# A change to a kernel

A Trainium2 kernel in Tile for eight cores. Each change is traced through the code before it is run; then its result is given, and at the end why.

## The inputs

From the reference program:

~~~python
D_MODEL = 1024
BATCH = 1
SEQ = 1024
DEPTH = 1
HEAD_DIM = 64
DSA_HEADS = 8
DIFF_HEADS = 4
DIFF_DIM = 64
IDX_HEADS = 8
IDX_DIM = 64
TOPK_MAX = 256
D_FF = 4 * D_MODEL
ROPE_THETA = 10000.0
EPS = 1e-6
Q_BLOCK = 128
NEG = -1e30
DSA_W = DSA_HEADS * HEAD_DIM
DIFF_W = DIFF_HEADS * 2 * DIFF_DIM
MIX_W = DSA_W + DIFF_W
IN_SIZES = (DSA_W, DSA_W, DSA_W,
            IDX_HEADS * IDX_DIM, IDX_DIM, IDX_HEADS,
            DIFF_W, DIFF_W, DIFF_W)
IN_COLS = int(sum(IN_SIZES))
SPLIT_POINTS = tuple(int(v) for v in np.cumsum(IN_SIZES)[:-1])
kernel_name = "hybrid_dsa_diffattn_sandwich_block"
f32 = jnp.float32
_drawn_inputs = setup_float32
def setup_float32(seed: int = 0) -> dict:
    key = jax.random.key(0)
    ks = jax.random.split(key, 16)
    nrm = jax.random.normal
    x = nrm(ks[0], (BATCH, SEQ, D_MODEL), f32)
    w_in = nrm(ks[1], (DEPTH, D_MODEL, IN_COLS), f32) * D_MODEL ** -0.5
    w_out = nrm(ks[2], (DEPTH, MIX_W, D_MODEL), f32) * MIX_W ** -0.5
    w_up = nrm(ks[3], (DEPTH, D_MODEL, D_FF), f32) * D_MODEL ** -0.5
    w_down = nrm(ks[4], (DEPTH, D_FF, D_MODEL), f32) * D_FF ** -0.5
    g_pre_mix = 1.0 + 0.02 * nrm(ks[5], (DEPTH, D_MODEL), f32)
    g_post_mix = 1.0 + 0.02 * nrm(ks[6], (DEPTH, D_MODEL), f32)
    g_pre_mlp = 1.0 + 0.02 * nrm(ks[7], (DEPTH, D_MODEL), f32)
    g_post_mlp = 1.0 + 0.02 * nrm(ks[8], (DEPTH, D_MODEL), f32)
    g_diff_sub = 1.0 + 0.02 * nrm(ks[9], (DEPTH, 2 * DIFF_DIM), f32)
    lambda_q1 = 0.1 * nrm(ks[10], (DEPTH, DIFF_DIM), f32)
    lambda_k1 = 0.1 * nrm(ks[11], (DEPTH, DIFF_DIM), f32)
    lambda_q2 = 0.1 * nrm(ks[12], (DEPTH, DIFF_DIM), f32)
    lambda_k2 = 0.1 * nrm(ks[13], (DEPTH, DIFF_DIM), f32)
    return {"x": x, "w_in": w_in, "w_out": w_out, "w_up": w_up, "w_down": w_down,
            "g_pre_mix": g_pre_mix, "g_post_mix": g_post_mix,
            "g_pre_mlp": g_pre_mlp, "g_post_mlp": g_post_mlp,
            "g_diff_sub": g_diff_sub,
            "lambda_q1": lambda_q1, "lambda_k1": lambda_k1,
            "lambda_q2": lambda_q2, "lambda_k2": lambda_k2}
def setup_float32(seed=0):
    import zlib
    import numpy as np
    out = dict(_drawn_inputs(seed))
    spreads = {}
    factors = {'g_post_mix': 3.651,
     'g_pre_mlp': 13.243,
     'g_post_mlp': 19.133,
     'g_diff_sub': 3.414,
     'lambda_q1': 8.0,
     'lambda_q2': 2.841}
    for name, (base, spread) in spreads.items():
        noise = np.random.default_rng([zlib.crc32(name.encode()), seed]).standard_normal(out[name].shape)
        drawn = base * np.exp(spread * noise) if base else spread * noise
        out[name] = __import__('jax').numpy.asarray(drawn.astype(out[name].dtype))
    for name, factor in factors.items():
        out[name] = (out[name] * factor).astype(out[name].dtype)
    return out
def setup_inputs():
    return {k: jnp.asarray(v).astype(jnp.bfloat16) for k, v in setup_float32(0).items()}
~~~

## The kernel

This version passes the check below.

~~~python
import math
import ml_dtypes
import numpy as np
import concourse.bass as bass
import concourse.tile as tile
from concourse import mybir
BF = mybir.dt.bfloat16
F32 = mybir.dt.float32
ALU = mybir.AluOpType
ACTF = mybir.ActivationFunctionType
AX = mybir.AxisListType
S = 1024
D = 1024
OQA, OKA, OVA, OQI, OKI, OWI, OQD, OKD, OVD = 0, 512, 1024, 1536, 2048, 2112, 2120, 2632, 3144
TOPK = 256
NROUND = 8
SAFE = (60.0 * 8.0) ** 2
EPS = 1e-6
BIGM = 1e30
GROUPS = [list(range(8))]
def input_shard_spec():
    return {}
def _consts():
    bf = ml_dtypes.bfloat16
    inv = 1.0 / (10000.0 ** (np.arange(0, 64, 2, dtype=np.float32) / 64))
    ang = np.arange(S, dtype=np.float32)[:, None] * inv[None, :]
    cos, sin = np.cos(ang), np.sin(ang)
    cs = np.stack([np.tile(cos, (1, 4)), np.tile(sin, (1, 4))], 1)
    csn = np.concatenate([cos, cos, -sin, sin], 1)
    rot = np.zeros((128, 128), np.float32)
    for b in range(2):
        for d in range(32):
            rot[64 * b + d, 64 * b + d + 32] = -1.0
            rot[64 * b + d + 32, 64 * b + d] = 1.0
    pos = np.arange(128)[None, :] * 8 + np.arange(8)[:, None]
    caus = np.where(np.arange(S)[None, None, :] <= pos[:, :, None], 0.0, -BIGM)
    cs_k = cs.reshape(8, 128, 2, 128).transpose(1, 0, 2, 3)
    cs_o = csn.reshape(128, 8, 128).transpose(1, 0, 2)
    idn = np.stack([np.eye(128), rot.T], 1)
    c = {"csk": cs_k, "cso": cs_o, "caus": caus, "idn": idn}
    return {k: np.ascontiguousarray(v).astype(bf) for k, v in c.items()}
def kernel(tc: tile.TileContext, ins: dict, outs: list) -> None:
    nc = tc.nc
    out = outs[0]
    C = {k: nc.inline_tensor(v, name=k + "_const") for k, v in _consts().items()}
    pid = nc.partition_id()
    x = ins["x"][0]
    w_in = ins["w_in"][0].rearrange("(k p) c -> p k c", p=128)
    w_out = ins["w_out"][0].rearrange("(k p) c -> p k c", p=128)
    w_up = ins["w_up"][0].rearrange("(k p) c -> p k c", p=128)
    w_down = ins["w_down"][0].rearrange("(k p) c -> p k c", p=128)
    ld = nc.sync.dma_start
    lda = nc.scalar.dma_start
    ldp = nc.gpsimd.dma_start
    V, A, P, G = nc.vector, nc.scalar, nc.tensor, nc.gpsimd
    from contextlib import ExitStack
    es = ExitStack()
    with es:
        cst = es.enter_context(tc.sbuf_pool(name="cst", bufs=1))
        big = es.enter_context(tc.sbuf_pool(name="big", bufs=1))
        ps = es.enter_context(tc.psum_pool(name="ps", bufs=1))
        KB = 1024
        def T(name, shape, dt, kb):
            return big.tile(shape, dt, name=name, offset=int(kb * KB))
        def psA(name, dt=F32, n=1024):
            return ps.tile([128, n], dt, name=name, tag="A", bufs=2)
        def after(inst, prev):
            tc.add_manual_dep(inst.ins, prev.ins.name, mybir.DependencyInfo(mybir.DependencyClass.NoSync, mybir.DependencyReason.DATA), reason="order")
        def psB(name, dt=F32, n=512):
            return ps.tile([128, n], dt, name=name, tag="B", bufs=4)
        idn = cst.tile([128, 2, 128], BF, name="idn")
        ld(out=idn[:], in_=C["idn"][:])
        ident, rotT = idn[:, 0, :], idn[:, 1, :]
        g2 = cst.tile([16, 128], BF, name="g2")
        lda(out=g2[0:8, :], in_=ins["g_pre_mix"][0].rearrange("(k p) -> k p", p=128))
        lda(out=g2[8:16, :], in_=ins["g_pre_mlp"][0].rearrange("(k p) -> k p", p=128))
        xs = [T(f"x{t}", [128, D], BF, 2 * t) for t in range(8)]
        for t in range(8):
            ld(out=xs[t][:], in_=x[128 * t : 128 * t + 128, :])
        wkv = T("wkv", [128, 8, 256], BF, 42)
        for j, off in enumerate((OKA, OKD)):
            ld(out=wkv[:, :, 64 * j : 64 * j + 64], in_=w_in[:, :, bass.ds(pid * 64 + off, 64)])
        csk = T("csk", [128, 8, 2, 128], BF, 64)
        ld(out=csk[:], in_=C["csk"][:])
        widx = T("widx", [128, 8, 584], BF, 32)
        ld(out=widx[:], in_=w_in[:, :, OQI : OQI + 584])
        xo = cst.tile([128, D], BF, name="xo")
        ld(out=xo[:], in_=x.rearrange("(i r) d -> i r d", r=8)[:, bass.ds(pid, 1), :])
        cson = cst.tile([128, 128], BF, name="cson")
        ld(out=cson[:], in_=C["cso"][bass.ds(pid, 1), :, :])
        for j, off in enumerate((OVA, OVD)):
            ld(out=wkv[:, :, 128 + 64 * j : 192 + 64 * j], in_=w_in[:, :, bass.ds(pid * 64 + off, 64)])
        caus = cst.tile([128, S], BF, name="caus")
        ld(out=caus[:], in_=C["caus"][bass.ds(pid, 1), :, :])
        wqs = []
        for a, off in enumerate((OQA, OQD)):
            w = T(f"wq{a}", [128, 8, 512], BF, 112 + 8 * a)
            ld(out=w[:], in_=w_in[:, :, off : off + 512])
            wqs.append(w)
        ones = cst.tile([128, 128], BF, name="ones")
        V.memset(ones[:], 1.0)
        mhalf = cst.tile([128, 8], F32, name="mhalf")
        V.memset(mhalf[:], -0.5)
        def rsqrt(dst, ms):
            G.tensor_tensor(out=dst, in0=ms, in1=mhalf[:, 0 : ms.shape[-1]], op=ALU.pow)
        def rsqrt_eps(dst, ms):
            V.tensor_scalar(out=ms, in0=ms, scalar1=EPS, scalar2=None, op0=ALU.add)
            rsqrt(dst, ms)
        jks = []
        def mean_sq(dst, src, n, w=None):
            w = w or src.shape[-1]
            jk = T(f"junk{len(jks)}", [128, w], BF, 82)
            jks.append(jk)
            return A.activation(out=jk[:], in_=src, func=ACTF.Square, scale=float(n) ** -0.5, accum_out=dst)
        pe_order = ExitStack()
        pe_order.enter_context(tc.manual_schedule(engines={mybir.EngineType.PE}))
        pg = psB("pg", BF)
        P.transpose(out=pg[:, 0:16], in_=g2[:], identity=ident[0:16, 0:16])
        gT = cst.tile([128, 16], F32, name="gT")
        V.tensor_copy(out=gT[:], in_=pg[:, 0:16])
        ssk = cst.tile([128, 8], F32, name="ssk")
        rk = cst.tile([128, 8], F32, name="rk")
        hT = T("hT", [128, 8, S], BF, 16)
        csr = T("csr", [128, 2, S], BF, 84)
        for hf in range(2):
            for j in range(4):
                mean_sq(ssk[:, 4 * hf + j : 4 * hf + j + 1], xs[4 * hf + j][:], D)
            rsqrt_eps(rk[:, 4 * hf : 4 * hf + 4], ssk[:, 4 * hf : 4 * hf + 4])
            for k in range(8):
                pt = psA("pt", BF, 512) if k % 4 == 3 else psB("pt", BF)
                for j in range(4):
                    P.transpose(out=pt[:, 128 * j : 128 * j + 128], in_=xs[4 * hf + j][:, 128 * k : 128 * k + 128], identity=ident)
                dst = hT[:, k, 512 * hf : 512 * hf + 512]
                V.tensor_scalar(out=dst, in0=pt[:], scalar1=gT[:, k : k + 1], scalar2=None, op0=ALU.mult)
        csr_act = [None, None]
        def csr_half(hf):
            dr = T(f"dr{hf}", [128, 4, 128], BF, 92 + hf)
            for j in range(4):
                V.tensor_scalar(out=dr[:, j, :], in0=ident, scalar1=rk[:, 4 * hf + j : 4 * hf + j + 1], scalar2=None, op0=ALU.mult)
            pc = psA("pc")
            for a in range(2):
                for j in range(4):
                    P.matmul(pc[:, 512 * a + 128 * j : 512 * a + 128 * j + 128], lhsT=csk[:, 4 * hf + j, a, :], rhs=dr[:, j, :], start=True, stop=True)
            csr_act[hf] = A.activation(out=csr[:, :, 512 * hf : 512 * hf + 512], in_=pc[:].rearrange("p (a s) -> p a s", a=2), func=ACTF.Copy)
        rix = [0]
        def rope_t(dst, raw_ps, hf):
            i = rix[0] % 3
            rix[0] += 1
            raw = T(f"raw{rix[0]}", [128, 512], BF, 70.5 + 3 * i)
            t1 = T(f"rt1{rix[0]}", [128, 512], BF, 71.5 + 3 * i)
            t2 = T(f"rt2{rix[0]}", [128, 512], BF, 72.5 + 3 * i)
            sl = slice(512 * hf, 512 * hf + 512)
            A.activation(out=raw[:], in_=raw_ps, func=ACTF.Copy)
            def finish():
                rp = psB("rot")
                P.matmul(rp[:], lhsT=rotT, rhs=raw[:], start=True, stop=True)
                V.tensor_tensor(out=t1[:], in0=raw[:], in1=csr[:, 0, sl], op=ALU.mult)
                V.tensor_tensor(out=t2[:], in0=rp[:], in1=csr[:, 1, sl], op=ALU.mult)
                V.tensor_tensor(out=dst, in0=t1[:], in1=t2[:], op=ALU.add)
            return finish
        def gather(dst, src):
            with tc.collective(replica_groups=GROUPS, shared_outs=[dst[:]], sems=1) as cc:
                (recv,) = cc.sems
                inc = cc.remote_dma_broadcast_einops(dst[:], src[:], remote_sem=recv, repeat="R p f -> S p R f")
                cc.wait_inc(recv, inc, acquire=[dst[:]])
        VW = 1042
        kvK = T("kvK", [128, 8, S], BF, 128)
        kvV = T("kvV", [128, 8, VW], BF, 144)
        km = T("km", [128, S], BF, 48)
        vm = T("vm", [128, VW], BF, 68)
        kiT = T("kiT", [128, S], BF, 80)
        wkd = T("wkd", [128, 8, 2, 64], BF, 46)
        def kproj(hf):
            pk = psB("pk")[:]
            for k in range(8):
                P.matmul(pk, lhsT=wkv[:, k, 0:128], rhs=hT[:, k, 512 * hf : 512 * hf + 512], start=(k == 0), stop=(k == 7))
            return rope_t(km[:, 512 * hf : 512 * hf + 512], pk, hf)
        def kiproj(hf):
            pk = psB("pki")[:]
            for k in range(8):
                P.matmul(pk, lhsT=wkd[:, k, :, :].rearrange("p a c -> p (a c)"), rhs=hT[:, k, 512 * hf : 512 * hf + 512], start=(k == 0), stop=(k == 7))
            return rope_t(kiT[:, 512 * hf : 512 * hf + 512], pk, hf)
        fk0 = kproj(0)
        csr_half(0)
        fk1 = kproj(1)
        fk0()
        wkd_copy = G.tensor_copy(out=wkd[:], in_=widx[:, :, 512:576].unsqueeze(2).to_broadcast([128, 8, 2, 64]))
        csr_half(1)
        fk1()
        gather(kvK, km)
        fi0 = kiproj(0)
        fi1 = kiproj(1)
        vmv = vm[:, 0:1040].rearrange("p (t a d) -> p t a d", t=8, a=2)
        G.memset(vm[:], 1.0)
        pv = psA("pv")
        def vproj(t):
            for k in range(8):
                P.matmul(pv[:, 128 * t : 128 * t + 128], lhsT=hT[:, k, 128 * t : 128 * t + 128], rhs=wkv[:, k, 128:256], start=(k == 0), stop=(k == 7))
        def vstore(t):
            A.activation(out=vmv[:, t, :, 0:64], in_=pv[:, 128 * t : 128 * t + 128].rearrange("p (a d) -> p a d", a=2), func=ACTF.Copy, scale=rk[:, t : t + 1])
        hTo = cst.tile([128, 8, 128], BF, name="hTo")
        for kk in range(2):
            pt = psB("pto", BF)
            for j in range(4):
                c = 512 * kk + 128 * j
                P.transpose(out=pt[:, 128 * j : 128 * j + 128], in_=xo[:, c : c + 128], identity=ident)
            V.tensor_tensor(
                out=hTo[:, 4 * kk : 4 * kk + 4, :],
                in0=pt[:].rearrange("p (j s) -> p j s", j=4),
                in1=gT[:, 4 * kk : 4 * kk + 4].unsqueeze(2).to_broadcast([128, 4, 128]),
                op=ALU.mult,
            )
        fi0()
        sso = cst.tile([128, 1], F32, name="sso")
        after(mean_sq(sso[:], xo[:], D), csr_act[1])
        rso = cst.tile([128, 1], F32, name="rso")
        rsqrt_eps(rso[:], sso[:])
        dro = cst.tile([128, 128], BF, name="dro")
        G.tensor_scalar(out=dro[:], in0=ident, scalar1=rso[:], scalar2=None, op0=ALU.mult)
        def rope_n(dst, raw_ps, nm, kb):
            raw = T("rn" + nm, [128, 8, 64], BF, kb)
            t1 = T("rn1" + nm, [128, 8, 64], BF, kb + 1)
            t2 = T("rn2" + nm, [128, 8, 64], BF, kb + 2)
            A.activation(out=raw[:].rearrange("p h d -> p (h d)"), in_=raw_ps, func=ACTF.Copy, scale=rso[:])
            V.tensor_tensor(out=t1[:], in0=raw[:], in1=cson[:, 0:64].unsqueeze(1).to_broadcast([128, 8, 64]), op=ALU.mult)
            for b in range(2):
                V.tensor_tensor(
                    out=t2[:, :, 32 * b : 32 * b + 32],
                    in0=raw[:, :, 32 - 32 * b : 64 - 32 * b],
                    in1=cson[:, 64 + 32 * b : 96 + 32 * b].unsqueeze(1).to_broadcast([128, 8, 32]),
                    op=ALU.mult,
                )
            V.tensor_tensor(out=dst, in0=t1[:], in1=t2[:], op=ALU.add)
        vproj(0)
        vproj(1)
        pq = psB("pqi")
        for k in range(8):
            P.matmul(pq[:], lhsT=hTo[:, k, :], rhs=widx[:, k, 0:512], start=(k == 0), stop=(k == 7))
        qin = T("qin", [128, 8, 64], BF, 55)
        rope_n(qin[:], pq[:], "i", 56)
        pw = psB("pw")
        for k in range(8):
            P.matmul(pw[:, 0:8], lhsT=hTo[:, k, :], rhs=widx[:, k, 576:584], start=(k == 0), stop=(k == 7))
        fi1()
        wix = cst.tile([128, 8], F32, name="wix")
        V.tensor_copy(out=wix[:], in_=pw[:, 0:8])
        dgw = cst.tile([128, 8, 128], BF, name="dgw")
        for h in range(8):
            A.activation(out=dgw[:, h, :], in_=ident, func=ACTF.Copy, scale=wix[:, h : h + 1])
        qn = T("qn", [128, 8, 2, 64], BF, 76.5)
        def qproj(a):
            pq2 = psB("pq2")
            for k in range(8):
                P.matmul(pq2[:], lhsT=hTo[:, k, :], rhs=wqs[a][:, k, :], start=(k == 0), stop=(k == 7))
            rope_n(qn[:, :, a, :], pq2[:], f"q{a}", 70.5 + 3 * a)
        ksq = T("ksq", [128, S], BF, 53)
        G.tensor_tensor(out=ksq[:], in0=km[:], in1=km[:], op=ALU.mult)
        pn = psA("pn")
        for n in range(2):
            P.matmul(pn[:, 512 * n : 512 * n + 512], lhsT=ones[:], rhs=ksq[:, 512 * n : 512 * n + 512], start=True, stop=True)
        V.tensor_reduce(out=vm[:, 1040:1041], in_=pn[:], axis=AX.X, op=ALU.max)
        vproj(2)
        qproj(0)
        vproj(3)
        qiT = cst.tile([128, 4, 128], BF, name="qiT")
        pt = psB("ptqi", BF)
        for m in range(4):
            P.transpose(out=pt[:, 128 * m : 128 * m + 128], in_=qin[:, 2 * m : 2 * m + 2, :].rearrange("p h d -> p (h d)"), identity=ident)
        V.tensor_copy(out=qiT[:].rearrange("p a b -> p (a b)"), in_=pt[:])
        psc = psA("psc")
        def logits(h):
            hp = 64 * (h % 2)
            pls = [psB("pl") for _ in range(2)]
            rl = [T(f"rl{h}_{n}", [128, 512], BF, 88 + 2 * (h % 2) + n) for n in range(2)]
            for n in range(2):
                P.matmul(pls[n][:], lhsT=qiT[hp : hp + 64, h // 2, :], rhs=kiT[hp : hp + 64, 512 * n : 512 * n + 512], start=True, stop=True)
            A.activation(out=rl[0][:], in_=pls[0][:], func=ACTF.Relu)
            V.tensor_scalar(out=rl[1][:], in0=pls[1][:], scalar1=0.0, scalar2=None, op0=ALU.max)
            return rl
        def weigh(h, rl):
            for n in range(2):
                P.matmul(psc[:, 512 * n : 512 * n + 512], lhsT=dgw[:, h, :], rhs=rl[n][:], start=(h == 0), stop=(h == 7))
        rls = [logits(0), logits(1)]
        qproj(1)
        for h in range(8):
            weigh(h, rls[h])
            if h < 6:
                rls.append(logits(h + 2))
        qT = cst.tile([128, 8, 128], BF, name="qT")
        pt = psB("ptq", BF, 1024)
        for r in range(8):
            P.transpose(out=pt[:, 128 * r : 128 * r + 128], in_=qn[:, r, :, :].rearrange("p a d -> p (a d)"), identity=ident)
        A.activation(out=qT[:].rearrange("p a b -> p (a b)"), in_=pt[:], func=ACTF.Copy)
        for t in range(4, 8):
            vproj(t)
        for t in range(8):
            vstore(t)
        gather(kvV, vm)
        amax = cst.tile([128, 1], F32, name="amax")
        V.tensor_reduce(out=amax[:], in_=psc[:], axis=AX.X, op=ALU.max, apply_absolute_value=True)
        bnd = cst.tile([128, 1], F32, name="bnd")
        V.tensor_scalar(out=bnd[:], in0=amax[:], scalar1=1.001, scalar2=1e-20, op0=ALU.mult, op1=ALU.add)
        ibnd = cst.tile([128, 1], F32, name="ibnd")
        V.reciprocal(out=ibnd[:], in_=bnd[:])
        sc = T("sc", [128, S], F32, 0)
        sc_inst = V.scalar_tensor_tensor(out=sc[:], in0=psc[:], scalar=ibnd[:], in1=caus[:], op0=ALU.mult, op1=ALU.add)
        dumpd = T("dumpd", [128, S], BF, 4)
        dumpa = T("dumpa", [128, S], BF, 6)
        step = [2.003 / 3.0 ** (i + 1) for i in range(NROUND + 1)]
        t1 = cst.tile([128, 1], F32, name="t1", bufs=3)
        t2 = cst.tile([128, 1], F32, name="t2", bufs=3)
        V.memset(t1[:], -1.0 + step[0])
        V.memset(t2[:], -1.0 + 2 * step[0])
        def sm(name):
            return cst.tile([128, 1], F32, name=name, bufs=3)
        for i in range(NROUND):
            last = i == NROUND - 1
            nxt = 0.0 if last else step[i + 1]
            ca, cd = sm("ca"), sm("cd")
            sgn = A.activation(out=dumpa[:], in_=sc[:], func=ACTF.Sign, bias=t2[:], scale=-1.0, accum_out=ca[:])
            sign0 = sgn if i == 0 else sign0
            p1, p2 = sm("p1"), sm("p2")
            V.tensor_scalar(out=p1[:], in0=t1[:], scalar1=nxt - step[i], scalar2=None, op0=ALU.add)
            V.tensor_scalar(out=p2[:], in0=t1[:], scalar1=(step[i] if last else 2 * nxt) - step[i], scalar2=None, op0=ALU.add)
            V.tensor_scalar(out=dumpd[:], in0=sc[:], scalar1=t1[:], scalar2=None, op0=ALU.is_ge, op1=ALU.add, accum_out=cd[:])
            q1, q2 = sm("q1"), sm("q2")
            V.tensor_scalar(out=q1[:], in0=cd[:], scalar1=TOPK - 0.5, scalar2=step[i], op0=ALU.is_ge, op1=ALU.mult)
            V.tensor_scalar(out=q2[:], in0=ca[:], scalar1=S - 2.0 * TOPK + 1.0, scalar2=step[i], op0=ALU.is_le, op1=ALU.mult)
            t2n, t1n = sm("t2"), sm("t1")
            V.scalar_tensor_tensor(out=t2n[:], in0=q1[:], scalar=q2[:], in1=p2[:], op0=ALU.add, op1=ALU.add)
            V.scalar_tensor_tensor(out=t1n[:], in0=q1[:], scalar=q2[:], in1=p1[:], op0=ALU.add, op1=ALU.add)
            t1, t2 = t1n, t2n
        lo, hi = t1, t2
        def late(inst):
            after(inst, wkd_copy)
        lmb = cst.tile([128, 4, 64], BF, name="lmb")
        for j, n in enumerate(("lambda_q1", "lambda_k1", "lambda_q2", "lambda_k2")):
            late(ldp(out=lmb[:, j, :], in_=ins[n][0:1, :].to_broadcast([128, 64])))
        gsb = cst.tile([128, 128], BF, name="gsb")
        late(ldp(out=gsb[:], in_=ins["g_diff_sub"][0:1, :].to_broadcast([128, 128])))
        gpm = cst.tile([128, D], BF, name="gpm")
        late(ldp(out=gpm[:], in_=ins["g_post_mix"][0:1, :].to_broadcast([128, D])))
        gpl = cst.tile([128, D], BF, name="gpl")
        late(ldp(out=gpl[:], in_=ins["g_post_mlp"][0:1, :].to_broadcast([128, D])))
        lpr = cst.tile([128, 2, 64], F32, name="lpr")
        G.tensor_tensor(out=lpr[:], in0=lmb[:, 0:4:2, :], in1=lmb[:, 1:4:2, :], op=ALU.mult)
        def later(inst):
            after(inst, sc_inst)
            return inst
        rob = cst.tile([128, 1], BF, name="rob")
        later(V.tensor_copy(out=rob[:], in_=rso[:]))
        rinv = cst.tile([128, 1], F32, name="rinv")
        V.reciprocal(out=rinv[:], in_=rob[:])
        lsm = cst.tile([128, 2], F32, name="lsm")
        later(V.tensor_reduce(out=lsm[:], in_=lpr[:], axis=AX.X, op=ALU.add))
        lex = cst.tile([128, 2], F32, name="lex")
        after(A.activation(out=lex[:], in_=lsm[:], func=ACTF.Exp), sign0)
        lam = cst.tile([128, 1], F32, name="lam")
        lam_init = 0.8 - 0.6 * math.exp(0.0)
        V.scalar_tensor_tensor(out=lam[:], in0=lex[:, 0:1], scalar=lam_init, in1=lex[:, 1:2], op0=ALU.add, op1=ALU.subtract)
        gs8 = cst.tile([128, 128], F32, name="gs8")
        G.tensor_scalar(out=gs8[:], in0=gsb[:], scalar1=1.0 - lam_init, scalar2=None, op0=ALU.mult)
        qsq = T("qsq", [128, 16, 64], BF, 82)
        qn3 = qn[:].rearrange("p r a d -> p (r a) d")
        G.tensor_tensor(out=qsq[:], in0=qn3, in1=qn3, op=ALU.mult)
        qss = T("qss", [128, 16, 32], F32, 94)
        G.tensor_tensor(out=qss[:], in0=qsq[:, :, 0:32], in1=qsq[:, :, 32:64], op=ALU.add)
        w = 16
        while w:
            G.tensor_tensor(out=qss[:, :, 0:w], in0=qss[:, :, 0:w], in1=qss[:, :, w : 2 * w], op=ALU.add)
            w //= 2
        qmx = cst.tile([128, 1], BF, name="qmx")
        V.tensor_reduce(out=qmx[:], in_=qss[:, :, 0], axis=AX.X, op=ALU.max)
        pqm = psB("pqm", BF)
        P.transpose(out=pqm[0:1, 0:128], in_=qmx[:], identity=ident)
        qn2 = cst.tile([1, 1], F32, name="qn2")
        V.tensor_reduce(out=qn2[:], in_=pqm[0:1, 0:128], axis=AX.X, op=ALU.max)
        kn2 = cst.tile([1, 1], F32, name="kn2")
        V.tensor_reduce(out=kn2[:], in_=kvV[0:1, :, 1040], axis=AX.X, op=ALU.max)
        flag = cst.tile([1, 1], mybir.dt.int32, name="flag")
        V.tensor_scalar(out=flag[:], in0=qn2[:], scalar1=kn2[:], scalar2=SAFE, op0=ALU.mult, op1=ALU.is_le)
        mix = cst.tile([128, D], BF, name="mix")
        PT = [T(f"PT{g}", [128, 8, 2, 4, 128], BF, 96 + 16 * g) for g in range(2)]
        for g in range(2):
            for kb in range(1, 8):
                late(G.memset(PT[g][:, kb, :, :, 0 : 16 * kb], 0.0))
        def pv_diff(g):
            accs = [psB("accd") for _ in range(2)]
            for j in range(4):
                h0 = 2 * ((4 * g + j) // 2)
                o0 = 130 * (j % 2)
                for kb in range(8):
                    P.matmul(
                        accs[j // 2][:, o0 : o0 + 130].rearrange("p (a d) -> p a d", a=2),
                        lhsT=PT[g][:, kb, 1, j, :],
                        rhs=kvV[:, h0 : h0 + 2, 130 * kb + 65 : 130 * kb + 130],
                        start=(kb == 0),
                        stop=(kb == 7),
                    )
            ri = cst.tile([128, 2, 2], F32, name="ri", bufs=2)
            ri2 = cst.tile([128, 2], F32, name="ri2", bufs=2)
            dt2 = cst.tile([128, 2, 2, 64], F32, name="dt2")
            od = cst.tile([128, 2, 2, 64], F32, name="od")
            for h in range(2):
                o = accs[h][:, 0:260].rearrange("p (c a d) -> p c a d", c=2, a=2)
                V.reciprocal(out=ri[:, h, :], in_=o[:, :, 0, 64])
                V.tensor_tensor(out=ri2[:, h : h + 1], in0=ri[:, h, 1:2], in1=lam[:], op=ALU.mult)
                V.tensor_scalar(out=dt2[:, h, :, :], in0=o[:, 1, :, 0:64], scalar1=ri2[:, h : h + 1], scalar2=None, op0=ALU.mult)
                V.scalar_tensor_tensor(out=od[:, h, :, :], in0=o[:, 0, :, 0:64], scalar=ri[:, h, 0:1], in1=dt2[:, h, :, :], op0=ALU.mult, op1=ALU.subtract)
            ss = cst.tile([128, 2], F32, name="dss", bufs=2)
            djk = cst.tile([128, 128], BF, name="djk")
            for h in range(2):
                A.activation(out=djk[:], in_=od[:, h, :, :].rearrange("p a d -> p (a d)"), func=ACTF.Square, scale=128.0**-0.5, accum_out=ss[:, h : h + 1])
            rs = cst.tile([128, 2], F32, name="drs", bufs=2)
            rsqrt_eps(rs[:], ss[:])
            for h in range(2):
                c = 512 + 256 * g + 128 * h
                V.scalar_tensor_tensor(out=mix[:, c : c + 128], in0=od[:, h, :, :].rearrange("p a d -> p (a d)"), scalar=rs[:, h : h + 1], in1=gs8[:], op0=ALU.mult, op1=ALU.mult)
        for g in range(2):
            for kb in range(8):
                q0 = 16 * kb
                n = 128 - q0
                st = psA("st")
                sv = st[:].rearrange("p (a z) -> p a z", a=2)[:, :, 0 : 4 * n].rearrange("p a (j n) -> p a j n", j=4)
                for j in range(4):
                    r = 4 * g + j
                    for a in range(2):
                        P.matmul(sv[:, a, j, :], lhsT=kvK[64 * a : 64 * a + 64, r, 128 * kb : 128 * kb + 128], rhs=qT[64 * a : 64 * a + 64, r, q0:128], start=(a == 0 or j == 0), stop=(a == 0))
                P.matmul(sv[:, 1, :, 0:16], lhsT=caus[:, 128 * kb : 128 * kb + 128], rhs=ident[:, q0 : q0 + 16].unsqueeze(1).to_broadcast([128, 4, 16]), start=False, stop=True)
                A.activation(out=PT[g][:, kb, :, :, q0:128], in_=sv, func=ACTF.Exp, scale=0.125)
            pv_diff(g)
        cs = sm("cs")
        A.activation(out=dumpa[:], in_=sc[:], func=ACTF.Sign, bias=hi[:], scale=-1.0, accum_out=cs[:])
        ge = T("ge", [128, S], BF, 8)
        V.tensor_scalar(out=ge[:], in0=sc[:], scalar1=lo[:], scalar2=None, op0=ALU.is_ge)
        gt = T("gt", [128, S], BF, 10)
        V.tensor_scalar(out=gt[:], in0=sc[:], scalar1=hi[:], scalar2=None, op0=ALU.is_ge)
        room = sm("room")
        V.tensor_scalar(out=room[:], in0=cs[:], scalar1=0.5, scalar2=TOPK + 0.5 - 0.5 * S, op0=ALU.mult, op1=ALU.add)
        cum = T("cum", [128, S], F32, 12)
        se = T("se", [128, S], BF, 4)
        sel = T("sel", [128, S], BF, 6)
        selT = T("selT", [128, 8, 128], BF, 92)
        for n in range(2):
            sl = slice(512 * n, 512 * n + 512)
            V.tensor_tensor_scan(out=cum[:, sl], data0=ge[:, sl], data1=gt[:, sl], initial=0.0 if n == 0 else cum[:, 511:512], op0=ALU.add, op1=ALU.subtract)
            V.scalar_tensor_tensor(out=se[:, sl], in0=cum[:, sl], scalar=room[:], in1=ge[:, sl], op0=ALU.is_le, op1=ALU.mult)
            V.tensor_tensor(out=sel[:, sl], in0=se[:, sl], in1=gt[:, sl], op=ALU.max)
            ptm = psB("ptm", BF)
            for j in range(4):
                c = 512 * n + 128 * j
                P.transpose(out=ptm[:, 128 * j : 128 * j + 128], in_=sel[:, c : c + 128], identity=ident)
            A.activation(out=selT[:, 4 * n : 4 * n + 4, :], in_=ptm[:].rearrange("p (j s) -> p j s", j=4), func=ACTF.Copy)
        pe_order.close()
        fv = nc.values_load(flag[0:1, 0:1], min_val=0, max_val=1)
        with tc.If(fv < 1):
            mbias = T("mbias", [128, S], BF, 4)
            V.tensor_scalar(out=mbias[:], in0=sel[:], scalar1=-1.0, scalar2=BIGM, op0=ALU.add, op1=ALU.mult)
            V.tensor_tensor(out=mbias[:], in0=mbias[:], in1=caus[:], op=ALU.min)
            dump2 = T("dump2", [128, S], BF, 8)
            for a, bias in ((1, caus), (0, mbias)):
                for g in range(2):
                    mx = cst.tile([128, 4], F32, name="mx", bufs=2)
                    dg = T(f"dg{a}{g}", [128, 4, 128], BF, 10 + g)
                    for j in range(4):
                        r = 4 * g + j
                        sp = psA("sp")
                        for n in range(2):
                            P.matmul(sp[:, 512 * n : 512 * n + 512], lhsT=qT[64 * a : 64 * a + 64, r, :], rhs=kvK[64 * a : 64 * a + 64, r, 512 * n : 512 * n + 512], start=True, stop=True)
                        V.tensor_tensor_reduce(out=dump2[:], in0=sp[:], in1=bias[:], scale=1.0, scalar=-3.0e38, op0=ALU.add, op1=ALU.max, accum_out=mx[:, j : j + 1])
                        V.tensor_scalar(out=dg[:, j, :], in0=ident, scalar1=mx[:, j : j + 1], scalar2=-1.0, op0=ALU.mult, op1=ALU.mult)
                    for kb in range(8):
                        q0 = 16 * kb
                        n = 128 - q0
                        st = psB("st2")
                        sv = st[:, 0 : 4 * n].rearrange("p (j n) -> p j n", j=4)
                        P.matmul(sv, lhsT=ones[:], rhs=dg[:, :, q0:128], start=True, stop=False)
                        P.matmul(sv, lhsT=bias[:, 128 * kb : 128 * kb + 128], rhs=ident[:, q0:128].unsqueeze(1).to_broadcast([128, 4, n]), start=False, stop=False)
                        for j in range(4):
                            r = 4 * g + j
                            P.matmul(sv[:, j, :], lhsT=kvK[64 * a : 64 * a + 64, r, 128 * kb : 128 * kb + 128], rhs=qT[64 * a : 64 * a + 64, r, q0:128], start=False, stop=(j == 3))
                        A.activation(out=PT[g][:, kb, a, :, q0:128], in_=sv, func=ACTF.Exp, scale=0.125)
                    if a == 1:
                        pv_diff(g)
        for g in range(2):
            acc = psB("acca")
            for kb in range(8):
                q0 = 16 * kb
                pa = PT[g][:, kb, 0, :, q0:128]
                V.tensor_tensor(out=pa, in0=pa, in1=selT[:, kb, q0:128].unsqueeze(1).to_broadcast([128, 4, 128 - q0]), op=ALU.mult)
            for kb in range(8):
                for j in range(4):
                    r = 4 * g + j
                    P.matmul(acc[:, 65 * j : 65 * j + 65], lhsT=PT[g][:, kb, 0, j, :], rhs=kvV[:, r, 130 * kb : 130 * kb + 65], start=(kb == 0 and j == 0), stop=(kb == 7 and j == 3))
            av = acc[:, 0:260].rearrange("p (j d) -> p j d", j=4)
            ra = cst.tile([128, 4], F32, name="ra", bufs=2)
            V.reciprocal(out=ra[:], in_=av[:, :, 64])
            V.tensor_tensor(out=mix[:, 256 * g : 256 * g + 256].rearrange("p (j d) -> p j d", j=4), in0=av[:, :, 0:64], in1=ra[:].unsqueeze(2).to_broadcast([128, 4, 64]), op=ALU.mult)
        wo = T("wo", [128, 8, D], BF, 64)
        ld(out=wo[:], in_=w_out)
        wu = [None] * 8
        for k in (4, 5, 6, 7, 2, 3, 0, 1):
            wu[k] = T(f"wu{k}", [128, 4096], BF, 8 * k)
            ld(out=wu[k][:], in_=w_up[:, k, :])
        wd = [None] * 16
        for j in (4, 5, 6, 7, 8, 9, 10, 11, 12, 13, 14, 15, 0, 1, 2, 3):
            wd[j] = T(f"wd{j}", [128, 2, D], BF, 64 + 4 * j)
            ld(out=wd[j][:], in_=w_down[:, 2 * j : 2 * j + 2, :])
        mixT = cst.tile([128, 8, 128], BF, name="mixT")
        for kk in (1, 0):
            pt = psB("ptx", BF)
            for j in range(4):
                c = 128 * (4 * kk + j)
                P.transpose(out=pt[:, 128 * j : 128 * j + 128], in_=mix[:, c : c + 128], identity=ident)
            A.activation(out=mixT[:, 4 * kk : 4 * kk + 4, :], in_=pt[:].rearrange("p (j s) -> p j s", j=4), func=ACTF.Copy)
        y = psA("y")
        yss = cst.tile([128, 2], F32, name="yss")
        for n in range(2):
            sl = slice(512 * n, 512 * n + 512)
            for i, k in enumerate((4, 5, 6, 7, 0, 1, 2, 3)):
                P.matmul(y[:, sl], lhsT=mixT[:, k, :], rhs=wo[:, k, sl], start=(i == 0), stop=(i == 7))
            jk = T(f"yjk{n}", [128, 512], BF, 138 + n)
            A.activation(out=jk[:], in_=y[:, sl], func=ACTF.Square, scale=float(D) ** -0.5, accum_out=yss[:, n : n + 1])
        yms = cst.tile([128, 1], F32, name="yms")
        V.tensor_scalar(out=yms[:], in0=yss[:, 0:1], scalar1=yss[:, 1:2], scalar2=EPS, op0=ALU.add, op1=ALU.add)
        yrs = cst.tile([128, 1], F32, name="yrs")
        rsqrt(yrs[:], yms[:])
        ptb = T("ptb", [128, D], BF, 128)
        x1 = T("x1", [128, D], F32, 130)
        u2 = T("u2", [128, 32, 128], BF, 144)
        fin = T("fin", [128, D], BF, 134)
        urs = [T(f"ur{j}", [128, 512], BF, 136 + j) for j in range(2)]
        a1T = cst.tile([128, 8, 128], BF, name="a1T")
        for kk in range(2):
            sl = slice(512 * kk, 512 * kk + 512)
            V.scalar_tensor_tensor(out=ptb[:, sl], in0=y[:, sl], scalar=yrs[:], in1=gpm[:, sl], op0=ALU.mult, op1=ALU.mult)
            pt = psB("pta")
            for j in range(4):
                c = 512 * kk + 128 * j
                P.matmul(pt[:, 128 * j : 128 * j + 128], lhsT=xo[:, c : c + 128], rhs=dro[:], start=True, stop=False)
                P.matmul(pt[:, 128 * j : 128 * j + 128], lhsT=ptb[:, c : c + 128], rhs=dro[:], start=False, stop=True)
            for j in range(4):
                k = 4 * kk + j
                if j % 2:
                    a1_last = A.activation(out=a1T[:, k, :], in_=pt[:, 128 * j : 128 * j + 128], func=ACTF.Copy, scale=gT[:, 8 + k : 9 + k])
                else:
                    a1_lastv = V.tensor_scalar(out=a1T[:, k, :], in0=pt[:, 128 * j : 128 * j + 128], scalar1=gT[:, 8 + k : 9 + k], scalar2=None, op0=ALU.mult)
        for f4 in range(8):
            pu = psB("pu")
            for j in range(4):
                f = 4 * f4 + j
                for k in range(8):
                    P.matmul(pu[:, 128 * j : 128 * j + 128], lhsT=wu[k][:, 128 * f : 128 * f + 128], rhs=a1T[:, k, :], start=(k == 0), stop=(k == 7))
            ur = urs[f4 % 2]
            A.activation(out=ur[:], in_=pu[:], func=ACTF.Relu)
            V.tensor_tensor(out=u2[:, 4 * f4 : 4 * f4 + 4, :].rearrange("p a b -> p (a b)"), in0=ur[:], in1=ur[:], op=ALU.mult)
        after(V.scalar_tensor_tensor(out=x1[:], in0=y[:], scalar=yrs[:], in1=gpm[:], op0=ALU.mult, op1=ALU.mult), a1_lastv)
        V.tensor_tensor(out=x1[:], in0=x1[:], in1=xo[:], op=ALU.add)
        ss1 = cst.tile([128, 1], F32, name="ss1")
        jk1 = T("jk1", [128, D], BF, 140)
        jk1_act = A.activation(out=jk1[:], in_=x1[:], func=ACTF.Square, scale=float(D) ** -0.5, accum_out=ss1[:])
        r1 = cst.tile([128, 1], F32, name="r1")
        rsqrt_eps(r1[:], ss1[:])
        rho = cst.tile([128, 1], F32, name="rho")
        V.tensor_tensor(out=rho[:], in0=r1[:], in1=rinv[:], op=ALU.mult)
        irho = cst.tile([128, 1], F32, name="irho")
        V.reciprocal(out=irho[:], in_=rho[:])
        irho2 = cst.tile([128, 1], F32, name="irho2")
        V.tensor_tensor(out=irho2[:], in0=irho[:], in1=irho[:], op=ALU.mult)
        zeps = cst.tile([128, 1], F32, name="zeps")
        V.scalar_tensor_tensor(out=zeps[:], in0=irho2[:], scalar=EPS, in1=irho2[:], op0=ALU.mult, op1=ALU.mult)
        y2 = psA("y2")
        zss = cst.tile([128, 2], F32, name="zss")
        for n in range(2):
            sl = slice(512 * n, 512 * n + 512)
            for i in range(32):
                f = (i + 8) % 32
                P.matmul(y2[:, sl], lhsT=u2[:, f, :], rhs=wd[f // 2][:, f % 2, sl], start=(i == 0), stop=(i == 31))
            jk = T(f"zjk{n}", [128, 512], BF, 138 + n)
            A.activation(out=jk[:], in_=y2[:, sl], func=ACTF.Square, scale=float(D) ** -0.5, accum_out=zss[:, n : n + 1])
        zms = cst.tile([128, 1], F32, name="zms")
        V.tensor_scalar(out=zms[:], in0=zss[:, 0:1], scalar1=zss[:, 1:2], scalar2=zeps[:], op0=ALU.add, op1=ALU.add)
        zrs = cst.tile([128, 1], F32, name="zrs")
        rsqrt(zrs[:], zms[:])
        zt = T("zt", [128, D], F32, 140)
        for n in range(2):
            sl = slice(512 * n, 512 * n + 512)
            V.scalar_tensor_tensor(out=zt[:, sl], in0=y2[:, sl], scalar=zrs[:], in1=gpl[:, sl], op0=ALU.mult, op1=ALU.mult)
            V.tensor_tensor(out=fin[:, sl], in0=zt[:, sl], in1=x1[:, sl], op=ALU.add)
        every = T("every", [128, 8, D], BF, 0)
        gather(every, fin)
        nc.sync.dma_start(out=out[0].rearrange("(i r) d -> i r d", r=8), in_=every[:])
~~~

## The check

Each version is built for the chip and then run in the instruction-level simulator with its race detector on. The run must end, and the outputs must be finite and agree with the reference within bounds. A version can fail by a data race, a semaphore race, a deadlock, NaN or inf, wrong values, a read of memory that it has not written, or a refusal by the build. The simulator fills memory that was never written with NaN and refuses most reads of bytes that still belong to an earlier tile. Tile gives a tile its slot at its first write; tiles of one tag take their slots in the order in which the code first writes them, while other ready work may be reordered; a deadlock over slots is found when the kernel is built. The race detector takes semaphore waits and drains, with what follows from them, as order. Queue order serves between TensorE's matmuls and transposes, except in the row-tile case below; on another engine it does not order a compute instruction's write after an earlier compute instruction's read, whatever the distance. It also counts as data races, when nothing orders them, two engines on one PSUM bank and 32-partition quadrant, reads included; two matmuls from different row tiles of one tiling mode into one bank and quadrant; and two Pool instructions in which different Q7 cores both read or both write the same 16 partitions, the cores being counted from each operand's start partition. A wait on an engine's compute instruction covers its earlier compute instructions. Most reads of SBUF or PSUM bytes last written under another tensor's name are refused, padding included.

## Change 1, to the kernel above

~~~diff
--- before.py
+++ after.py
@@ -114,6 +114,10 @@
             return A.activation(out=jk[:], in_=src, func=ACTF.Square, scale=float(n) ** -0.5, accum_out=dst)
         pe_order = ExitStack()
         pe_order.enter_context(tc.manual_schedule(engines={mybir.EngineType.PE}))
+        def warm(n):
+            pw_ = psB("warm")
+            for _ in range(n):
+                P.matmul(pw_[:], lhsT=ones[:], rhs=xo[:, 0:512], start=True, stop=True)
         pg = psB("pg", BF)
         P.transpose(out=pg[:, 0:16], in_=g2[:], identity=ident[0:16, 0:16])
         gT = cst.tile([128, 16], F32, name="gT")
@@ -180,16 +184,6 @@
             for k in range(8):
                 P.matmul(pk, lhsT=wkd[:, k, :, :].rearrange("p a c -> p (a c)"), rhs=hT[:, k, 512 * hf : 512 * hf + 512], start=(k == 0), stop=(k == 7))
             return rope_t(kiT[:, 512 * hf : 512 * hf + 512], pk, hf)
-        fk0 = kproj(0)
-        csr_half(0)
-        fk1 = kproj(1)
-        fk0()
-        wkd_copy = G.tensor_copy(out=wkd[:], in_=widx[:, :, 512:576].unsqueeze(2).to_broadcast([128, 8, 2, 64]))
-        csr_half(1)
-        fk1()
-        gather(kvK, km)
-        fi0 = kiproj(0)
-        fi1 = kiproj(1)
         vmv = vm[:, 0:1040].rearrange("p (t a d) -> p t a d", t=8, a=2)
         G.memset(vm[:], 1.0)
         pv = psA("pv")
@@ -198,6 +192,10 @@
                 P.matmul(pv[:, 128 * t : 128 * t + 128], lhsT=hT[:, k, 128 * t : 128 * t + 128], rhs=wkv[:, k, 128:256], start=(k == 0), stop=(k == 7))
         def vstore(t):
             A.activation(out=vmv[:, t, :, 0:64], in_=pv[:, 128 * t : 128 * t + 128].rearrange("p (a d) -> p a d", a=2), func=ACTF.Copy, scale=rk[:, t : t + 1])
+        fk0 = kproj(0)
+        csr_half(0)
+        fk1 = kproj(1)
+        fk0()
         hTo = cst.tile([128, 8, 128], BF, name="hTo")
         for kk in range(2):
             pt = psB("pto", BF)
@@ -210,9 +208,11 @@
                 in1=gT[:, 4 * kk : 4 * kk + 4].unsqueeze(2).to_broadcast([128, 4, 128]),
                 op=ALU.mult,
             )
-        fi0()
+        csr_half(1)
+        fk1()
+        gather(kvK, km)
         sso = cst.tile([128, 1], F32, name="sso")
-        after(mean_sq(sso[:], xo[:], D), csr_act[1])
+        after(mean_sq(sso[:], xo[:], D), csr_act[0])
         rso = cst.tile([128, 1], F32, name="rso")
         rsqrt_eps(rso[:], sso[:])
         dro = cst.tile([128, 128], BF, name="dro")
@@ -231,8 +231,6 @@
                     op=ALU.mult,
                 )
             V.tensor_tensor(out=dst, in0=t1[:], in1=t2[:], op=ALU.add)
-        vproj(0)
-        vproj(1)
         pq = psB("pqi")
         for k in range(8):
             P.matmul(pq[:], lhsT=hTo[:, k, :], rhs=widx[:, k, 0:512], start=(k == 0), stop=(k == 7))
@@ -241,32 +239,36 @@
         pw = psB("pw")
         for k in range(8):
             P.matmul(pw[:, 0:8], lhsT=hTo[:, k, :], rhs=widx[:, k, 576:584], start=(k == 0), stop=(k == 7))
-        fi1()
         wix = cst.tile([128, 8], F32, name="wix")
         V.tensor_copy(out=wix[:], in_=pw[:, 0:8])
         dgw = cst.tile([128, 8, 128], BF, name="dgw")
         for h in range(8):
             A.activation(out=dgw[:, h, :], in_=ident, func=ACTF.Copy, scale=wix[:, h : h + 1])
+        wkd_copy = G.tensor_copy(out=wkd[:], in_=widx[:, :, 512:576].unsqueeze(2).to_broadcast([128, 8, 2, 64]))
+        fi0 = kiproj(0)
+        fi1 = kiproj(1)
+        fi0()
+        qiT = cst.tile([128, 4, 128], BF, name="qiT")
+        pt = psB("ptqi", BF)
+        for m in range(4):
+            P.transpose(out=pt[:, 128 * m : 128 * m + 128], in_=qin[:, 2 * m : 2 * m + 2, :].rearrange("p h d -> p (h d)"), identity=ident)
+        V.tensor_copy(out=qiT[:].rearrange("p a b -> p (a b)"), in_=pt[:])
         qn = T("qn", [128, 8, 2, 64], BF, 76.5)
         def qproj(a):
             pq2 = psB("pq2")
             for k in range(8):
                 P.matmul(pq2[:], lhsT=hTo[:, k, :], rhs=wqs[a][:, k, :], start=(k == 0), stop=(k == 7))
-            rope_n(qn[:, :, a, :], pq2[:], f"q{a}", 70.5 + 3 * a)
+            rope_n(qn[:, :, a, :], pq2[:], f"q{a}", 73.5 - 3 * a)
+        qproj(0)
+        fi1()
         ksq = T("ksq", [128, S], BF, 53)
         G.tensor_tensor(out=ksq[:], in0=km[:], in1=km[:], op=ALU.mult)
         pn = psA("pn")
         for n in range(2):
             P.matmul(pn[:, 512 * n : 512 * n + 512], lhsT=ones[:], rhs=ksq[:, 512 * n : 512 * n + 512], start=True, stop=True)
         V.tensor_reduce(out=vm[:, 1040:1041], in_=pn[:], axis=AX.X, op=ALU.max)
-        vproj(2)
-        qproj(0)
-        vproj(3)
-        qiT = cst.tile([128, 4, 128], BF, name="qiT")
-        pt = psB("ptqi", BF)
-        for m in range(4):
-            P.transpose(out=pt[:, 128 * m : 128 * m + 128], in_=qin[:, 2 * m : 2 * m + 2, :].rearrange("p h d -> p (h d)"), identity=ident)
-        V.tensor_copy(out=qiT[:].rearrange("p a b -> p (a b)"), in_=pt[:])
+        vproj(0)
+        vproj(1)
         psc = psA("psc")
         def logits(h):
             hp = 64 * (h % 2)
@@ -281,21 +283,22 @@
             for n in range(2):
                 P.matmul(psc[:, 512 * n : 512 * n + 512], lhsT=dgw[:, h, :], rhs=rl[n][:], start=(h == 0), stop=(h == 7))
         rls = [logits(0), logits(1)]
-        qproj(1)
+        vproj(2)
         for h in range(8):
             weigh(h, rls[h])
             if h < 6:
                 rls.append(logits(h + 2))
+        qproj(1)
+        for t in range(3, 8):
+            vproj(t)
+        for t in range(8):
+            vstore(t)
+        gather(kvV, vm)
         qT = cst.tile([128, 8, 128], BF, name="qT")
         pt = psB("ptq", BF, 1024)
         for r in range(8):
             P.transpose(out=pt[:, 128 * r : 128 * r + 128], in_=qn[:, r, :, :].rearrange("p a d -> p (a d)"), identity=ident)
         A.activation(out=qT[:].rearrange("p a b -> p (a b)"), in_=pt[:], func=ACTF.Copy)
-        for t in range(4, 8):
-            vproj(t)
-        for t in range(8):
-            vstore(t)
-        gather(kvV, vm)
         amax = cst.tile([128, 1], F32, name="amax")
         V.tensor_reduce(out=amax[:], in_=psc[:], axis=AX.X, op=ALU.max, apply_absolute_value=True)
         bnd = cst.tile([128, 1], F32, name="bnd")
@@ -328,7 +331,7 @@
             V.tensor_scalar(out=q2[:], in0=ca[:], scalar1=S - 2.0 * TOPK + 1.0, scalar2=step[i], op0=ALU.is_le, op1=ALU.mult)
             t2n, t1n = sm("t2"), sm("t1")
             V.scalar_tensor_tensor(out=t2n[:], in0=q1[:], scalar=q2[:], in1=p2[:], op0=ALU.add, op1=ALU.add)
-            V.scalar_tensor_tensor(out=t1n[:], in0=q1[:], scalar=q2[:], in1=p1[:], op0=ALU.add, op1=ALU.add)
+            t1_last = V.scalar_tensor_tensor(out=t1n[:], in0=q1[:], scalar=q2[:], in1=p1[:], op0=ALU.add, op1=ALU.add)
             t1, t2 = t1n, t2n
         lo, hi = t1, t2
         def late(inst):
@@ -376,7 +379,7 @@
         qn2 = cst.tile([1, 1], F32, name="qn2")
         V.tensor_reduce(out=qn2[:], in_=pqm[0:1, 0:128], axis=AX.X, op=ALU.max)
         kn2 = cst.tile([1, 1], F32, name="kn2")
-        V.tensor_reduce(out=kn2[:], in_=kvV[0:1, :, 1040], axis=AX.X, op=ALU.max)
+        after(V.tensor_reduce(out=kn2[:], in_=kvV[0:1, :, 1040], axis=AX.X, op=ALU.max), t1_last)
         flag = cst.tile([1, 1], mybir.dt.int32, name="flag")
         V.tensor_scalar(out=flag[:], in0=qn2[:], scalar1=kn2[:], scalar2=SAFE, op0=ALU.mult, op1=ALU.is_le)
         mix = cst.tile([128, D], BF, name="mix")
@@ -428,7 +431,11 @@
                         P.matmul(sv[:, a, j, :], lhsT=kvK[64 * a : 64 * a + 64, r, 128 * kb : 128 * kb + 128], rhs=qT[64 * a : 64 * a + 64, r, q0:128], start=(a == 0 or j == 0), stop=(a == 0))
                 P.matmul(sv[:, 1, :, 0:16], lhsT=caus[:, 128 * kb : 128 * kb + 128], rhs=ident[:, q0 : q0 + 16].unsqueeze(1).to_broadcast([128, 4, 16]), start=False, stop=True)
                 A.activation(out=PT[g][:, kb, :, :, q0:128], in_=sv, func=ACTF.Exp, scale=0.125)
-            pv_diff(g)
+                warm(3 if kb < 4 else 1)
+                if g == 1 and kb == 3:
+                    pv_diff(0)
+        pv_diff(1)
+        warm(6)
         cs = sm("cs")
         A.activation(out=dumpa[:], in_=sc[:], func=ACTF.Sign, bias=hi[:], scale=-1.0, accum_out=cs[:])
         ge = T("ge", [128, S], BF, 8)
@@ -482,6 +489,7 @@
                         A.activation(out=PT[g][:, kb, a, :, q0:128], in_=sv, func=ACTF.Exp, scale=0.125)
                     if a == 1:
                         pv_diff(g)
+        pe_order.enter_context(tc.manual_schedule(engines={mybir.EngineType.PE}))
         for g in range(2):
             acc = psB("acca")
             for kb in range(8):
@@ -497,15 +505,18 @@
             V.reciprocal(out=ra[:], in_=av[:, :, 64])
             V.tensor_tensor(out=mix[:, 256 * g : 256 * g + 256].rearrange("p (j d) -> p j d", j=4), in0=av[:, :, 0:64], in1=ra[:].unsqueeze(2).to_broadcast([128, 4, 64]), op=ALU.mult)
         wo = T("wo", [128, 8, D], BF, 64)
-        ld(out=wo[:], in_=w_out)
+        wo_ld = ld(out=wo[:], in_=w_out)
         wu = [None] * 8
-        for k in (4, 5, 6, 7, 2, 3, 0, 1):
+        for k in (4, 7, 6, 5, 2, 3, 0, 1):
             wu[k] = T(f"wu{k}", [128, 4096], BF, 8 * k)
-            ld(out=wu[k][:], in_=w_up[:, k, :])
+            i = ld(out=wu[k][:], in_=w_up[:, k, :])
+            if k in (5, 2, 3, 0, 1):
+                after(i, wo_ld)
         wd = [None] * 16
         for j in (4, 5, 6, 7, 8, 9, 10, 11, 12, 13, 14, 15, 0, 1, 2, 3):
             wd[j] = T(f"wd{j}", [128, 2, D], BF, 64 + 4 * j)
             ld(out=wd[j][:], in_=w_down[:, 2 * j : 2 * j + 2, :])
+        warm(4)
         mixT = cst.tile([128, 8, 128], BF, name="mixT")
         for kk in (1, 0):
             pt = psB("ptx", BF)
@@ -521,6 +532,7 @@
                 P.matmul(y[:, sl], lhsT=mixT[:, k, :], rhs=wo[:, k, sl], start=(i == 0), stop=(i == 7))
             jk = T(f"yjk{n}", [128, 512], BF, 138 + n)
             A.activation(out=jk[:], in_=y[:, sl], func=ACTF.Square, scale=float(D) ** -0.5, accum_out=yss[:, n : n + 1])
+        warm(9)
         yms = cst.tile([128, 1], F32, name="yms")
         V.tensor_scalar(out=yms[:], in0=yss[:, 0:1], scalar1=yss[:, 1:2], scalar2=EPS, op0=ALU.add, op1=ALU.add)
         yrs = cst.tile([128, 1], F32, name="yrs")
@@ -537,8 +549,10 @@
             pt = psB("pta")
             for j in range(4):
                 c = 512 * kk + 128 * j
-                P.matmul(pt[:, 128 * j : 128 * j + 128], lhsT=xo[:, c : c + 128], rhs=dro[:], start=True, stop=False)
-                P.matmul(pt[:, 128 * j : 128 * j + 128], lhsT=ptb[:, c : c + 128], rhs=dro[:], start=False, stop=True)
+                P.matmul(pt[:, 128 * j : 128 * j + 128], lhsT=xo[:, c : c + 128], rhs=dro[:], start=(j == 0), stop=False)
+            for j in range(4):
+                c = 512 * kk + 128 * j
+                P.matmul(pt[:, 128 * j : 128 * j + 128], lhsT=ptb[:, c : c + 128], rhs=dro[:], start=False, stop=(j == 3))
             for j in range(4):
                 k = 4 * kk + j
                 if j % 2:
@@ -587,6 +601,7 @@
             sl = slice(512 * n, 512 * n + 512)
             V.scalar_tensor_tensor(out=zt[:, sl], in0=y2[:, sl], scalar=zrs[:], in1=gpl[:, sl], op0=ALU.mult, op1=ALU.mult)
             V.tensor_tensor(out=fin[:, sl], in0=zt[:, sl], in1=x1[:, sl], op=ALU.add)
+        pe_order.close()
         every = T("every", [128, 8, D], BF, 0)
         gather(every, fin)
         nc.sync.dma_start(out=out[0].rearrange("(i r) d -> i r d", r=8), in_=every[:])
~~~

### Trace

1. Hunks in order.
 - `warm(n)`: new tag "B" tile, n matmuls of `ones` by `xo[:, 0:512]`, one bank.
 - The K-projection block moves below `vproj`/`vstore`. `psA("pv")` and `G.memset(vm[:], 1.0)` are now stated before it.
 - The `hTo` transposes move ahead of `csr_half(1)`, `fk1()` and `gather(kvK, km)`. `sso` is tied to `csr_act[0]`.
 - `vproj(0)` and `vproj(1)` move down. `wkd_copy`, the `kiproj` calls and the `qiT` block come after `dgw`. `qproj` scratch becomes `73.5 - 3 * a`.
 - `vproj` calls spread around `weigh`, `qproj(1)` comes after `weigh`, and `gather(kvV, vm)` precedes `qT`.
 - `t1_last` is captured, and `kn2` is tied to it.
 - `warm` calls join the `st` loop; `pv_diff(0)` moves to g=1, kb=3; `pv_diff(1)` and `warm(6)` follow the loop.
 - PE manual order is reopened after the `If` and closed before the last gather.
 - `wu` loads are reordered, five of them behind `wo_ld`. `warm(4)` and `warm(9)` are added.
 - `pta` flags become one start per bank and one stop.

2. `warm`. Tile `[128, 512]` F32 is 2 KiB, one bank, tag "B" with 4 slots. Operands: `ones` was written by `V.memset`, `xo` by a load near the top; both are in `cst` with bufs=1 and are never rewritten. Output is 512 columns, K=128, M=128, all legal. Repeated `start=True` writes are TensorE over TensorE from the full array, so queue order serves. Nothing reads the tile, so it is released after its own matmuls. The next "B" tile is written by PE as well, with its own start or a transpose, so no stale sum is read.

3. Names after the move. `csr_half(0)` runs before `csr_act[0]` is used; `wkd_copy` is bound before `late`; `vproj` is defined before its first call; `t1_last` is bound in the loop before `kn2`. The new `i = ld(...)` in the `wu` loop is overwritten by later loops before any use. No unbound name appears.

4. Does stating `pv` before `pc` cost a slot? A tile gets its slot at first write. Tag "A" first writes now run pc(0), pc(1), pn, pv at `vproj(0)`, psc. There are 2 slots of 2 banks. pc(0) is freed by `csr_act[0]`, pc(1) by `csr_act[1]`. pn takes one slot, pv the other. psc needs pn freed: the reader is `V.tensor_reduce(out=vm[:, 1040:1041], in_=pn[:]...)`, which waits for `ksq`, hence `km`, and for `G.memset(vm[:], 1.0)`. All of that precedes it on PE. pv is freed by the eight `vstore` calls, which need `vproj(7)`, placed before the first `st`. psc is freed by `amax` and `sc_inst`. So `st` gets a slot without depending on later PE work.

5. `pv` contents. `vproj(t)` writes columns 128t; t=0..3 share bank 0, t=4..7 bank 1. Each group's start clears bits, not data, and each group runs k=0..7 without another `pv` group inside it. In between come `psc` and other tiles, in other banks. Data for t=0 survives until `vstore(0)`.

6. Tag "B" on PE in manual order: pk, pk, rot, pto, pto, rot, pqi, pw, pki, pki, rot, ptqi, pq2, rot, then pl pairs. Each is drained by ACT or V from work that depends on earlier PE instructions only. `fi0`'s matmul needs `raw` from `kiproj(0)`, already issued. `ptqi` needs `qin`, which needs `rso`; `rso` comes from `xo` through ACT, V and Pool, with no later PE instruction. `rls` is [0, 1]; weigh(0) is followed by logits(2), weigh(5) by logits(7), weigh(7) by none. At most four pl banks are live and their readers need no later PE instruction: `weigh(h)`, which frees the `rl` bytes, stands before `logits(h + 2)`. No cycle.

7. Scratch bytes. rope_t slots: km half 0 at 70.5, km half 1 at 73.5, kiT half 0 at 76.5, kiT half 1 at 70.5 again. `qproj(0)` now uses 73.5–76.5; its former holder finished in `fk1()`, placed earlier. Is `qproj(0)` in conflict with `fi1`, which is still open? `fi1` holds 70.5–73.5, disjoint. `qn` at 76.5–78.5 overlaps kiT half 0's raw and rt1, last read in `fi0()`, stated before `qproj(0)`. `qproj(1)` with 70.5–73.5 comes after `fi1()`. With the old formula `qproj(0)` would have met `fi1`'s live `raw`; the swap answers the move.

8. `vm` spans 68 to about 70.04 KiB, clear of `csk` (64–68) and of 70.5. `G.memset(vm)` precedes the V write of column 1040 and the `vstore` writes; Tile tracks those. Columns 1040 and 0:64 per head are written before `gather(kvV, vm)` in code. Column 1041 has the memset. `ksq` reads `km` after both `fk` calls.

9. `wkd_copy` later. It reads `widx[:, :, 512:576]`, loaded at the top, and `kiproj` follows it. `late` edges hang Pool loads and PT memsets on it. Does `wkd_copy` need any of these? No; its only inputs are `widx` and bytes 46–48. PT[1] at 112–128 overlaps `wqs`; its memsets wait for `qproj(1)`, which waits for no memset. Closed.

10. `kn2` after `t1_last`: both are on V. The threshold loop reads `sc`, never `kn2` or `flag`. No cycle. `flag` is first used at `values_load`.

11. `pv_diff(0)` at g=1, kb=3: by then all eight PT[0] exps are issued, and memsets cover the `0 : 16 * kb` columns. Its two "accd" tiles use two "B" slots; the warm tiles around them free themselves. `dt2` and `od` have one slot each and are drained before `pv_diff(1)` by V and ACT reads. For warm, kb=0..3 give 3 matmuls, kb=4..7 give 1; each is one tile. `pqm` before the loop needs `qmx` from `qn`, done after `qproj(1)`, earlier on PE.

12. Row tiles. `st` uses K=64 at 0 for bank a=0 and at 64 for bank a=1, unchanged; warm is on "B" banks only. The `pl` banks alternate between row tiles only through slots whose readers have been waited on. Closed.

13. Reopened PE order. An `ExitStack` takes new contexts after `close()`. PE then follows code order: acca twice, warm, ptx, y, warm, pta, pu, y2. acca needs V's products with `selT`; `selT` came from `ptm` before the `If`. y needs `mixT` and `wo`. y2 takes the second "A" slot while y is held for `x1`. Every wait is on earlier work.

14. Loads. `wo` is 64–80, `wu5` 40–48, `wu4` 32–40, `wu6` 48–56, `wu7` 56–64. Does `wo_ld` wait on any `wu`? It waits for the holders of 64–80 (`csk`, `vm`, scratch, `qn`), none fed by a `wu`. `wd` 0..3 wait for `wo` to be read by y and stand last. The edges only delay. No overlap between live tiles.

15. `pta`. The Trainium skill's PSUM page says that a first-matmul flag clears the bits of the whole 2 KiB bank on the written quadrants, and a matmul without it overwrites clear bits and adds on set ones. Bank of 512 columns: `xo` j=0 starts, clearing all and setting 0–127. j=1 writes 128–255 with clear bits: overwrite; likewise j=2 and j=3, up to 511. The `ptb` matmuls then add to their own columns. M=128 covers all quadrants. Could PE reorder so that j=1 precedes j=0? The reopened manual order fixes it, and matmuls complete in program order. `stop` has no effect on data. V and ACT reads of the bank are serialized by Tile.

16. Weighing. No slot cycle, no overlapping scratch, no unwritten read and no changed sum was found. The riskiest new access is `qproj(0)`'s scratch beside the open `fi1`, closed by `73.5 - 3 * a`; next is the single start in `pta`, closed by the bank-wide clear and the PE order. Remaining doubt lies in reopening the manual schedule after the `If`. The forecast is a pass.

Verdict before the run: it passes the check (chance of passing: 86 in 100).

### Result

The version passed the check.

## Why change 1 passed

A near version deadlocked:

~~~text
concourse.bass_interp.DeadlockException: Deadlock detected!
Tile PT1_859 (needed by I-867, InstMemset from kernel.py::389) is waiting for a slot of tag 'offset=114688 bytes=16384 bufs=1 align_bytes=32' of pool 'big' (bufs=1); live tiles on the bytes of that tag's free slots: wq1_148.
Tile rnq0_467 (needed by I-470, InstActivation from kernel.py::224) is waiting for a slot of tag 'offset=72192 bytes=1024 bufs=1 align_bytes=32' of pool 'big' (bufs=1); all of that tag's slots are held by raw4_441.
[cut]
~~~

From that version to this one:

~~~diff
--- before.py
+++ after.py
@@ -259,5 +259,5 @@
             for k in range(8):
                 P.matmul(pq2[:], lhsT=hTo[:, k, :], rhs=wqs[a][:, k, :], start=(k == 0), stop=(k == 7))
-            rope_n(qn[:, :, a, :], pq2[:], f"q{a}", 70.5 + 3 * a)
+            rope_n(qn[:, :, a, :], pq2[:], f"q{a}", 73.5 - 3 * a)
         qproj(0)
         fi1()
~~~

The riskiest place is the scratch of `qproj(0)`, now written while `fi1` is still open. `rope_t` puts `raw` at 70.5 + 3i KiB with i = `rix[0] % 3`; the fourth call, `kiproj(1)`, gets i=0, so `raw4` starts at 70.5 KiB (72192 bytes). Its last reads, the `rotT` matmul and the `t1` multiply, stand in `fi1()`, written after `qproj(0)`. With `70.5 + 3 * a`, `rnq0` wants those same bytes. Tiles on one placement are first written in code order, and the `t1` multiply writes `rt14` at 71.5 KiB, where `rn1q0` of `qproj(0)` is written earlier in the code and is computed from `rnq0`. So `rnq0` waits for `raw4`, whose release waits for that multiply, which waits for `rn1q0`.

The near version's message names this pair: `rnq0_467`, offset 72192, slot held by `raw4_441`. Its other line, `PT1_859` behind `wq1_148`, is likely a consequence: `wq1` is last read by `qproj(1)`, which lies behind the block. The links between the two are cut from the message.

`73.5 - 3 * a` sends `qproj(0)` to 73.5–76.5, whose earlier holder (`kproj(1)`) finished in `fk1()`, and `qproj(1)` to 70.5–73.5, written after `fi1()`. In the kernel before the change `fi1()` stood ahead of `qproj(0)`, which protected the old offsets.

The single start per `pta` bank also holds: on the PSUM page the flag clears the whole bank on the written quadrants, so the later column groups overwrite first and add next.

On a chip. No chip run of this version is shown, and a pass in the simulator leaves that open.

The trace in hindsight. The forecast was right, and step 7 decided it: it found 70.5–73.5 held by the open `fi1` and the swap that avoids it, which the near version's message confirms.

Step 3 is false in saying that the new `i` is overwritten "before any use": `after(i, wo_ld)` uses it in the same loop. No later line is affected.

Step 4 is false in "First writes now run pc(0), pc(1), pn, pv at `vproj(0)`, psc": `hf` transposes also take tag "A" for k=3 and k=7, four tiles ahead of pc(0). They are drained by V, so the conclusion stands.

Step 6 is false in its list "pk, pk, rot, pto, pto, rot, pqi": it starts after `pg` and the `pt` tiles, which also use "B"; nothing changes.

Step 13's reopening of the manual schedule rested on a guess about the builder; the pass settles that it builds.

To carry over. When a rope or projection call is moved ahead of the deferred finish of another, compare the byte ranges of both scratch sets, including the rotating index, and check that the old holder's last read is written before the new tile's first write.
